# A change to a kernel

A Trainium2 kernel in Tile. Each change is traced through the code before it is run; then its result is given, and at the end why.

## The inputs

From the reference program:

~~~python
D_MODEL = 1024
BATCH = 1
SEQ = 512
DEPTH = 1
DEC_BATCH = 1
DEC_SEQ = 1024
PAST_LEN = 128
GRID_W = 64
HGRN_HEADS = 4
HGRN_DK = 128
HGRN_DV = 128
HGRN_WIDTH = HGRN_HEADS * HGRN_DV
CHUNK = 64
NA_HEADS = 8
NA_DH = 64
NA_WIDTH = NA_HEADS * NA_DH
NA_KH_MAX = 8
NA_KW = 16
NA_QBLK = 16
NA_KBAND = 32
D_FF = 2816
EPS = 1e-6
IN_COLS = 5 * HGRN_WIDTH + 3 * NA_WIDTH
SPLITS = [HGRN_WIDTH, 2 * HGRN_WIDTH, 3 * HGRN_WIDTH, 4 * HGRN_WIDTH, 5 * HGRN_WIDTH,
          5 * HGRN_WIDTH + NA_WIDTH, 5 * HGRN_WIDTH + 2 * NA_WIDTH]
kernel_name = "hymba_hgrn2_natten_encoder"
_drawn_inputs = setup_inputs
def setup_inputs(seed: int = 0) -> dict:
    key = jax.random.key(seed)
    ks = jax.random.split(key, 14)
    n = jax.random.normal
    return {
        "x_prompt": n(ks[0], (BATCH, SEQ, D_MODEL), jnp.float32),
        "x_sample": n(ks[1], (DEC_BATCH, DEC_SEQ, D_MODEL), jnp.float32),
        "norm_mix_w": 1.0 + 0.1 * n(ks[2], (DEPTH, D_MODEL), jnp.float32),
        "w_in": n(ks[3], (DEPTH, D_MODEL, IN_COLS), jnp.float32) * D_MODEL ** -0.5,
        "hgrn_lb": 0.5 * n(ks[4], (DEPTH + 1, 2, HGRN_WIDTH), jnp.float32),
        "hgrn_gnorm_w": 1.0 + 0.1 * n(ks[5], (DEPTH, HGRN_DV), jnp.float32),
        "na_q_norm_w": 1.0 + 0.1 * n(ks[6], (DEPTH, NA_DH), jnp.float32),
        "na_k_norm_w": 1.0 + 0.1 * n(ks[7], (DEPTH, NA_DH), jnp.float32),
        "na_rpb": 0.1 * n(ks[8], (DEPTH, NA_HEADS, 2 * NA_KH_MAX - 1, 2 * NA_KW - 1), jnp.float32),
        "w_out": n(ks[9], (DEPTH, D_MODEL, D_MODEL), jnp.float32) * D_MODEL ** -0.5,
        "norm_ffn_w": 1.0 + 0.1 * n(ks[10], (DEPTH, D_MODEL), jnp.float32),
        "w_gate": n(ks[11], (DEPTH, D_MODEL, D_FF), jnp.float32) * D_MODEL ** -0.5,
        "w_up": n(ks[12], (DEPTH, D_MODEL, D_FF), jnp.float32) * D_MODEL ** -0.5,
        "w_down": n(ks[13], (DEPTH, D_FF, D_MODEL), jnp.float32) * D_FF ** -0.5,
    }
def setup_inputs(seed=0):
    import zlib
    import numpy as np
    out = dict(_drawn_inputs(seed))
    spreads = {}
    factors = {'hgrn_lb': 2.724, 'na_q_norm_w': 4.978, 'na_k_norm_w': 5.375, 'na_rpb': 5.641}
    for name, (base, spread) in spreads.items():
        noise = np.random.default_rng([zlib.crc32(name.encode()), seed]).standard_normal(out[name].shape)
        drawn = base * np.exp(spread * noise) if base else spread * noise
        out[name] = __import__('jax').numpy.asarray(drawn.astype(out[name].dtype))
    for name, factor in factors.items():
        out[name] = (out[name] * factor).astype(out[name].dtype)
    return out
~~~

## The kernel

This version passes the check below. Parts that the changes do not touch are left out, as marked.

~~~python
from contextlib import ExitStack
import concourse.bass as bass
import concourse.tile as tile
from concourse import mybir
from concourse.masks import make_identity
from concourse._compat import with_exitstack
F32 = mybir.dt.float32
F32R = mybir.dt.float32r
I32 = mybir.dt.int32
U8 = mybir.dt.uint8
AF = mybir.ActivationFunctionType
ALU = mybir.AluOpType
# ... lines 13 to 22 left out
LEVELS = [1, 2, 4, 8, 16, 32, 64]
# ... lines 24 to 28 left out
def cap(ap, off, dims):
    return bass.AP(tensor=ap.tensor, offset=ap.offset + off,
                   ap=[list(ap.ap[0])] + [list(d) for d in dims])
def dap(ap, off, dims):
    return bass.AP(tensor=ap.tensor, offset=ap.offset + off, ap=[list(d) for d in dims])
# ... lines 34 to 36 left out
def trunk(ctx, tc, x_p, x_s, xt_p, xt_s, nmw, w_in, lbw, gnw, qnw, knw, rpb, w_out, nfw, w_g, w_u, w_d,
# ... lines 38 to 42 left out
    X = {"s": x_s[0], "p": x_p[0]}
# ... lines 44 to 55 left out
    def mix_ps():
        return pm.tile([128, 512], F32, tag="pm", bufs=4, name="pm")
# ... lines 58 to 84 left out
    def load_w(src, shape):
        s = main.tile([128, 1024], F32, tag="wst", bufs=2, name="wst")
        w = main.tile([128, 2, 1024], F32R, tag="w", bufs=5, name="w")
        ld.dma_start(out=s.rearrange("p (a b) -> p a b", a=shape[0]), in_=src)
        last["act"] = act.copy(out=w[:, 0, :], in_=s)
# ... lines 90 to 92 left out
    def norm_t(load, wrow, pl, tag, bufs, sink, after=None, lag=1):
# ... lines 94 to 115 left out
        for g in range(2):
            ps = mix_ps()
# ... lines 118 to 121 left out
            last = act.copy(out=hi, in_=pv)
            if lo is not None:
                dve.tensor_tensor(out=lo, in0=pv, in1=f32(hi), op=ALU.subtract)
        if after is not None:
# ... lines 126 to 128 left out
    def mm_nat(xT, ts, ws, done):
        pss = {}
        for s, slot in enumerate(ws):
# ... lines 132 to 145 left out
    def mm_tr(ps, xT, w, t0=0, n=512):
# ... lines 147 to 176 left out
        while mix["credit"] >= 1:
            mix["credit"] -= 1
            if not micro():
                mix["credit"] = 0
    norms = {}
    def need(*keys):
        for k in keys:
            for _ in norms[k]:
                pass
    def finish():
        while micro():
            pass
        while extra:
            for _ in extra.pop():
                pass
    def set_mix(rate, window):
        def f():
            mix.update(rate=rate, window=window)
        return f
    def always():
        return True
    def w_nat(w, c0):
        return [lambda kk=kk: load_w(
            w[kk * 256:(kk + 1) * 256, c0:c0 + 512].rearrange("(k p) c -> p k c", p=128), (2, 512))
            for kk in range(4)]
    def w_tr(w, c0):
        return [lambda: load_w(w[:, c0:c0 + 128].rearrange("(k p) c -> p k c", p=128), (8, 128))]
    def in_nat_unit(b, c, hTs, groups, between):
        def done(t, ps):
            wide = b == "p" and c in (3, 4)
            ev = (n0 if wide else pls["actB"]).tile([128, 512], F32, tag="ev",
                                                    bufs=4 if wide else 2, name="ev")
            if b == "p":
                act.activation(out=ev, in_=ps, func=AF.Copy, scale=rs_p[:, t:t + 1])
            else:
                act.copy(out=ev, in_=ps)
            act.dma_start(out=dram[b, c][t * 128:t * 128 + 128, :], in_=ev)
        def run(ws):
            for ts in groups:
                if ts[0] == 4 and between is not None:
                    between()
                mm_nat(hTs[b], ts, ws, done)
        return run
    hgn = {"made": 0, "used": 0}
    def hgrn_units(b, h, hTs):
        H = T[b] // 512
        last = 4 * H - 1
        keep = []
        carry = {}
        sc = {}
        def gates(u, ps, i, g):
            pl = pls["hg_" + b]
            if i == 0:
                while hgn["made"] - hgn["used"] >= 2:
                    micro()
                hgn["made"] += 1
                thq = pl.tile([128, 512], F32, tag="tmp", bufs=2, name="thq")
                g["q"] = q = pl.tile([128, 512], F32, tag="q", bufs=2, name="q")
                if b == "p":
                    dve.tensor_tensor(out=q, in0=ps, in1=rows["p"], op=ALU.mult)
                    ps = q
                act.activation(out=thq, in_=ps, func=AF.Tanh, scale=0.5)
                dve.scalar_tensor_tensor(out=q, in0=thq, scalar=1.0, in1=ps, op0=ALU.add,
                                         op1=ALU.mult)
                g["F"] = pl.tile([128, 2, 512], F32, tag="F", bufs=2, name="F")
                return
            F, d = g["F"], i - 1
            if b == "p":
                dve.tensor_tensor(out=F[:, d, :], in0=ps, in1=rows["p"], op=ALU.mult)
                ps = F[:, d, :]
            act.activation(out=F[:, d, :], in_=ps, func=AF.Tanh, scale=0.5)
            j = d * 4 + h
            dve.tensor_scalar(out=F[:, d, :], in0=F[:, d, :], scalar1=c2[:, j:j + 1],
                              scalar2=c1[:, j:j + 1], op0=ALU.mult, op1=ALU.add)
        def half_mix(u, q, F):
            pl = pls["hg_" + b]
            KK = pl.tile([128, 2, 512], F32, tag="KK", bufs=2, name="KK")
            QQ = pl.tile([128, 2, 512], F32, tag="QQ", bufs=3, name="QQ")
            act.activation(out=KK, in_=F, func=AF.Copy, scale=-1.0, bias=1.0)
            dve.tensor_tensor(out=QQ[:, 0, :], in0=F[:, 1, :], in1=q, op=ALU.mult)
# ... lines 257 to 323 stand in the diff
                         .rearrange("(c p) e -> p c e", p=128))
            Kn = pl.tile([128, 2, 512], F32, tag="Kn", bufs=1, name="Kn")
            U = []
            given = [[c for c in range(4) if 4 * u + c != (last, 0)[d]] for d in range(2)]
            span = [slice(g[0] * 128, g[-1] * 128 + 128) for g in given]
            for d in range(2):
                ps = mix_ps()
                for c in given[d]:
                    cs = slice(c * 128, c * 128 + 128)
                    pe.transpose(ps[:, cs], KK[:, d, cs], ident)
                act.copy(out=Kn[:, d, span[d]], in_=ps[:, span[d]])
            yield
            for d in range(2):
                ps = mix_ps()
                for c in given[d]:
                    cs = slice(c * 128, c * 128 + 128)
                    pe.matmul(ps[:, cs], lhsT=Kn[:, d, cs], rhs=v[:, c, :], start=True, stop=True)
                U.append(ps)
            if u < H - 1:
                Ub = pl.tile([128, 512], F32, tag="Ub", bufs=1, name="Ub")
                act.copy(out=Ub[:, span[1]], in_=U[1][:, span[1]])
                U[1] = Ub
            def state(d, g, uc):
                s_, U_, tot_ = uc
                prev = g - 1 if d == 0 else g + 1
                Un = U_[:, (prev % 4) * 128:(prev % 4) * 128 + 128]
                out = s_[:, (g % 4) * 128:(g % 4) * 128 + 128]
                before = carry.get((d, prev))
                if before is None:
                    act.copy(out=out, in_=Un)
                else:
                    dve.scalar_tensor_tensor(out=out, in0=before,
                                             scalar=tot_[:, d, prev % 4:prev % 4 + 1], in1=Un,
                                             op0=ALU.mult, op1=ALU.add)
                carry[d, g] = out
            sc[u] = {"U": U, "tot": tot,
                     0: pl.tile([128, 512], F32, tag="S0", bufs=2, name="S0")}
            for c in range(4):
                g = 4 * u + c + 1
                if g > last:
                    break
                if g % 4 == 0:
                    nxt = pl.tile([128, 128], F32, tag="S0n", bufs=1, name="S0n")
                    state(0, g, (nxt, U[0], tot))
                else:
                    state(0, g, (sc[u][0], U[0], tot))
            keep.append((A, QQ, v))
            yield
            if u == H - 1:
                outs = []
                for uu in range(H - 1, -1, -1):
                    sc[uu][1] = pl.tile([128, 512], F32, tag="S1", bufs=2, name="S1")
                    for c in range(3, -1, -1):
                        g = 4 * uu + c
                        if g == last:
                            continue
                        src = sc[(g + 1) // 4]
                        state(1, g, (sc[uu][1], src["U"][1], src["tot"]))
                    outs.append((always, lambda uu=uu: out_half(uu)))
                queue[:0] = outs
        def out_half(u):
            pl = pls["hg_" + b]
            A, QQ, v = keep[u]
            hg = pl.tile([128, 4, 128], F32, tag="hg", bufs=2, name="hg")
            c0 = h * 128
            ld.dma_start(out=hg, in_=dram[b, 4][u * 512:u * 512 + 512, c0:c0 + 128]
                         .rearrange("(c p) e -> p c e", p=128))
            tg = pl.tile([128, 4, 128], F32, tag="tmp", bufs=2, name="tg")
            act.activation(out=tg, in_=hg, func=AF.Tanh, scale=0.5)
            dve.scalar_tensor_tensor(out=hg, in0=tg, scalar=1.0, in1=hg, op0=ALU.add, op1=ALU.mult)
            dve.tensor_tensor(out=hg, in0=hg, in1=cap(gw, 0, [[0, 4], [1, 128]]), op=ALU.mult)
            ps = mix_ps()
            for c in range(4):
                g = 4 * u + c
                cs = slice(c * 128, c * 128 + 128)
                jobs = [(A[:, c, :], v[:, c, :])]
                if (0, g) in carry:
                    jobs.append((QQ[:, 1, cs], carry[0, g]))
                if (1, g) in carry:
                    jobs.append((QQ[:, 0, cs], carry[1, g]))
                for i, (l, r) in enumerate(jobs):
                    pe.matmul(ps[:, cs], lhsT=l, rhs=r, start=i == 0, stop=i == len(jobs) - 1)
            yield
            sq = pl.tile([128, 512], F32, tag="tmp", bufs=2, name="sq")
            sm = pl.tile([128, 5, 4], F32, tag="hsm", bufs=2, name="sm")
            act.activation(out=sq, in_=ps, func=AF.Square)
            dve.tensor_reduce(out=sm[:, 0, :], in_=sq.rearrange("p (c e) -> p c e", c=4),
                              axis=AX.X, op=ALU.add)
            rsqrt(sm[:, 1, :], sm[:, 0, :], 4, 1.0 / 512, sm[:, 2:5, :])
            on = pl.tile([128, 4, 128], F32, tag="on", bufs=1, name="on")
            for c in range(4):
                dve.scalar_tensor_tensor(out=on[:, c, :], in0=ps[:, c * 128:c * 128 + 128],
                                         scalar=sm[:, 1, c:c + 1], in1=hg[:, c, :],
                                         op0=ALU.mult, op1=ALU.mult)
            yield
            po = mix_ps()
            for c in range(4):
                pe.transpose(po[:, c * 128:c * 128 + 128], on[:, c, :], ident)
            oT = pl.tile([128, 512], F32, tag="oT", bufs=1, name="oT")
            act.copy(out=oT, in_=po)
            act.dma_start(out=dram[b, "o", h][:, u * 512:u * 512 + 512], in_=oT)
            yield
        def run(ws):
            for u in range(H):
                g = {}
                for i in range(3):
                    p = dense_ps()
                    mm_tr(p, hTs[b][u], ws[i])
                    gates(u, p, i, g)
                queue.append((always, lambda u=u, g=g: half_mix(u, g["q"], g["F"])))
        return run
    def na_jobs(b):
        pl = pls["na_" + b]
        H = T[b] // 512
        nk = 384 if H == 2 else 256
        nch = nk // 128
        P, S = {}, {}
        bias = {(u, hh): pl.tile([128, 3, nk], F32, name=f"bias{u}{hh}")
                for u in range(H) for hh in range(2)} if H == 2 else None
        if H == 2:
            for bt in bias.values():
                pool.memset(bt, NEG)
        def raws(p):
            c0 = p * 128
            r = {}
            for i in (1, 0):
                for u in range(H):
                    r[u, i] = pl.tile([128, 4, 128], F32, tag="raw", bufs=4, name="raw")
                    ld.dma_start(out=r[u, i],
                                 in_=dram[b, 5 + i][u * 512:u * 512 + 512, c0:c0 + 128]
                                 .rearrange("(t p) c -> p t c", p=128))
            S["ss", p] = pl.tile([128, 5, 16 * H], F32, tag="nass", bufs=1, name="ss")
            P[p] = r
        def squares(p, i):
            for u in range(H):
                sq = pl.tile([128, 512], F32, tag="D", bufs=2, name="sq")
                act.activation(out=sq, in_=P[p][u, i].rearrange("p t c -> p (t c)"),
                               func=AF.Square)
                o = (u * 2 + i) * 8
                dve.tensor_reduce(out=S["ss", p][:, 0, o:o + 8],
                                  in_=sq.rearrange("p (n c) -> p n c", c=64),
                                  axis=AX.X, op=ALU.add)
        def root(p):
            ss = S["ss", p]
            rsqrt(ss[:, 1, :], ss[:, 0, :], 16 * H, 1.0 / 64, ss[:, 2:5, :])
        def scaled(p, u, i):
            rv = P[p][u, i].rearrange("p t (h d) -> p (t h) d", h=2)
            o = (u * 2 + i) * 8
            dve.tensor_tensor(out=rv, in0=rv, in1=cap(S["ss", p], 16 * H + o, [[1, 8], [0, 64]]),
                              op=ALU.mult)
            dd = pl.tile([128, 4, 2, 64], F32, tag="D", bufs=2, name="dd")
            dve.tensor_tensor(out=dd, in0=P[p][u, i].rearrange("p t (h d) -> p t h d", h=2),
                              in1=cap(qkw, i * 64, [[0, 4], [0, 2], [1, 64]]), op=ALU.mult)
            S["dd", p, u, i] = dd
        def turned(p, u, i):
            ps = mix_ps()
            dd = S.pop(("dd", p, u, i))
            for t in range(4):
                pe.transpose(ps[:, t * 128:t * 128 + 128],
                             dd[:, t, :, :].rearrange("p h d -> p (h d)"), ident)
            return ps
        def keys(p, u):
            if u == 0:
                for hh in range(2):
                    S["k", p, hh] = pl.tile([128, T[b]], F32R, tag="KS", bufs=4, name="KS")
            ps = turned(p, u, 1)
            for hh in range(2):
                k = S["k", p, hh][:, u * 512:u * 512 + 512]
                own, other = slice(hh * 64, hh * 64 + 64), slice(64 - hh * 64, 128 - hh * 64)
                act.copy(out=k[own], in_=ps[own])
                dve.tensor_tensor(out=k[other], in0=ps[own], in1=f32(k[own]), op=ALU.subtract)
        def queries(p, u):
            ps = turned(p, u, 0)
            for hh in range(2):
                own, other = slice(hh * 64, hh * 64 + 64), slice(64 - hh * 64, 128 - hh * 64)
                q = pl.tile([128, 2, 512], F32R, tag="QT", bufs=4, name="q")
                pv = cap(ps[own], 0, [[16, 4], [64, 8], [1, 16]])
                qh = q[own, 0, :].rearrange("p (j r c) -> p j r c", j=4, r=8)
                ql = q[own, 1, :].rearrange("p (j r c) -> p j r c", j=4, r=8)
                act.copy(out=qh, in_=pv)
                dve.tensor_tensor(out=ql, in0=pv, in1=f32(qh), op=ALU.subtract)
                act.copy(out=q[other], in_=f32(q[own]))
# ... lines 506 to 528 left out
        def step(n):
            if n >= 2:
                p, u, j = tiles[n - 2]
                back = mix_ps()
# ... lines 533 to 541 left out
            if 1 <= n <= len(tiles):
                pr = S.pop(("pr", n - 1))
                turn = []
                for hh in range(2):
                    if H == 1:
                        pp = mix_ps()[:, :512] if hh == 0 else turn[0]
                        o = hh * 256
                    else:
                        pp = back if hh == 0 and n >= 2 else mix_ps()
# ... lines 551 to 555 left out
            if n < len(tiles):
# ... lines 557 to 559 left out
                for hh in range(2):
                    q = S["q", p, u, hh]
                    if H == 1:
                        ps = logits[0] if hh else mix_ps()
                        logits.append(ps)
                        ps = ps[:, hh * 256:hh * 256 + 256]
                    else:
                        ps = mix_ps()[:, :nk]
                        logits.append(ps)
                    kv = cap(S["k", p, hh], k0 * 64 + BANDS[j], [[64, nk // 32], [1, 32]])
# ... lines 570 to 572 left out
            if 1 <= n <= len(tiles):
                if H == 1:
                    pT = pl.tile([128, 512], F32, tag="pT", bufs=2, name="pT")
                    act.copy(out=pT, in_=turn[0])
                    S["pT", n - 1] = [pT[:, hh * 256:hh * 256 + 256] for hh in range(2)]
                else:
                    S["pT", n - 1] = []
                    for hh in range(2):
                        pT = pl.tile([128, nk], F32, tag="pT", bufs=2, name="pT")
                        act.copy(out=pT, in_=turn[hh])
                        S["pT", n - 1].append(pT)
            if n >= 2:
                p, u, j = tiles[n - 2]
                if j == 0:
                    S["on"] = pl.tile([128, 512], F32, tag="on", bufs=1, name="on")
                act.copy(out=S["on"].rearrange("p (r j c) -> p j r c", r=8, j=4)[:, j],
                         in_=po.rearrange("p (r c) -> p r c", r=8))
                if j == 3:
                    act.dma_start(out=dram[b, "o", 4 + p][:, u * 512:u * 512 + 512], in_=S["on"])
# ... lines 592 to 683 left out
    def drive(units, ahead=2):
        ready = {}
        def load(i):
            if i < len(units) and i not in ready:
                ready[i] = [f() for f in units[i][0]]
        for i, (_, run, before, after) in enumerate(units):
            for a in range(ahead + 1 if i else 1):
                load(i + a)
            if before is not None:
                before()
# ... lines 694 to 696 left out
            if after is not None:
# ... lines 698 to 702 left out
    mk = cst.tile([128, 160], U8, name="mk")
# ... lines 704 to 720 left out
    def constants(pl):
        mf, lb, rp = raw["mf"], raw["lb"], raw["rp"]
        dve.tensor_copy(out=mk, in_=mf)
# ... lines 724 to 760 left out
    rows = {}
    def stats(b, rs, sm, pl, tag, bufs, queue_, ahead):
        n = T[b] // 128
        xs_ = []
        for i in range(n + ahead):
            if i < n:
                x = pl.tile([128, D], F32, tag=tag, bufs=bufs, name="xq")
                queue_.dma_start(out=x, in_=X[b][i * 128:i * 128 + 128, :])
# ... lines 769 to 777 left out
    def row_of(rs, t0, pl):
        ps = mix_ps()
        for t in range(4):
            pe.matmul(ps[:, t * 128:t * 128 + 128], lhsT=cap(rs, t0 + t, [[0, 128]]), rhs=ident,
                      start=True, stop=True)
        row = pl.tile([128, 512], F32, name="row")
        act.copy(out=row, in_=ps)
        return row
    def staged(b, u, kk, pool_, tag, bufs):
        t = pool_.tile([128, D], F32, tag=tag, bufs=bufs, name="xt")
        ld.dma_start(out=t.rearrange("p (k t) -> p k t", k=2),
                     in_=XT[b][kk * 256:kk * 256 + 256, u * 512:u * 512 + 512]
                     .rearrange("(k p) t -> p k t", p=128))
        return t.rearrange("p (k t) -> p k t", k=2)
    def norm_p(kk):
        if kk == 0:
            hT["p"] = [act_tiles("hp", "actB")]
        x = staged("p", 0, kk, n0, "xt", 4)
        for k in (2 * kk, 2 * kk + 1):
# ... lines 797 to 800 left out
    def norm_rest():
        sm = n0.tile([128, 5, 4], F32, name="sm")
        xq = []
        for t in range(4):
            x = n0.tile([128, D], F32, tag="xt", bufs=4, name="xq")
            st.dma_start(out=x, in_=X["p"][t * 128:t * 128 + 128, :])
# ... lines 807 to 815 left out
    def load_rows():
        rows["p"] = row_of(rs_p, 0, pls["hg_p"])
    def normed(u, pool_, row, xpool, tag, bufs):
        hT["s"][u] = act_tiles(f"hs{u}", pool_)
        for kk in range(4):
            x = staged("s", u, kk, xpool, tag, bufs)
            yield
            for k in (2 * kk, 2 * kk + 1):
# ... lines 824 to 828 left out
    def norm_s():
        hT["s"] = [None, None]
        def work():
            rows["rs"] = rs = cst.tile([128, 8], F32, name="rs_s")
# ... lines 833 to 835 left out
            row = row_of(rs, 0, pls["rows"])
# ... lines 837 to 847 left out
    def open_pool(name, side="right"):
        def f():
            stacks[name] = ExitStack()
            pls[name] = new_pool(stacks[name], name, side=side)
        return f
    def close_pool(name):
        stacks[name].close()
# ... lines 855 to 859 left out
    def load_hs1():
        def work():
            row = row_of(rows["rs"], 4, pls["na_p"])
            yield from normed(1, "actB", row, pls["na_p"], "xt", 2)
# ... lines 864 to 870 left out
    def load_oT(b, where, pl, tag, bufs):
        oT.setdefault(b, [])
        for u, w in where:
            a = act_tiles(f"o{b}{u}", w)
            for k in range(8):
# ... lines 876 to 878 left out
                act.copy(out=a[0][:, k, :], in_=s)
# ... lines 880 to 882 left out
    def load_x(b):
        xs[b] = []
        for t in range(T[b] // 128):
            x = pls["x1_" + b].tile([128, D], F32, tag="x1", bufs=T[b] // 128, name="x1")
            ld.dma_start(out=x, in_=X[b][t * 128:t * 128 + 128, :])
# ... lines 888 to 933 left out
    def gate_units_p():
        us, first, pair = [], [], []
# ... lines 936 to 961 left out
        for f in range(NFF):
            us.append([w_tr(w_g, f * 128) + w_tr(w_u, f * 128), gu(f), None, None])
        return us
    def store_g(j, c0, n, A, pl):
        S = {k: pl.tile([128, 512], F32, tag="S", bufs=3, name="S")[:, :n]
             for k in ("S1", "S3", "S2", "S4")}
        pool.tensor_tensor(out=S["S1"], in0=A["A21"], in1=A["A22"], op=ALU.add)
        pool.tensor_tensor(out=S["S3"], in0=A["A11"], in1=A["A21"], op=ALU.subtract)
        pool.tensor_tensor(out=S["S2"], in0=S["S1"], in1=A["A11"], op=ALU.subtract)
        pool.tensor_tensor(out=S["S4"], in0=A["A12"], in1=S["S2"], op=ALU.subtract)
        for k in ASIDE:
            (act if k in ("A11", "A22") else st).dma_start(out=g_d[k][j][:, c0:c0 + n],
                                                           in_={**A, **S}[k])
    def split(dst, src):
        act.copy(out=dst[0], in_=src)
        dve.tensor_tensor(out=dst[1], in0=src, in1=f32(dst[0]), op=ALU.subtract)
    def three(ps, l, r, start, stop, more=False):
        for i, (a, b_) in enumerate(((0, 0), (0, 1), (1, 0))):
            pe.matmul(ps, lhsT=l[a], rhs=r[b_], start=start and i == 0, stop=stop and i == 2,
                      skip_group_check=more)
    def gate_s():
        raw = {(u, g): h2["s", u][g] for u in range(2) for g in range(2) if ("s", u) in h2}
        A = {}
        def place(name, where):
            if where == "x1_s":
                o = [pls[where].tile([128, 2, 512], F32R, tag="x1", bufs=8, name=f"op{name}")
                     for _ in range(4)]
                A[name] = [[t[:, 0, :], t[:, 1, :]] for t in o]
            else:
                o = pls[where].tile([128, 2, 4, 512], F32R, name=f"op{name}",
                                    **({} if where == "aop" else {"tag": "actT", "bufs": 2}))
                A[name] = [[o[:, i, k, :] for i in range(2)] for k in range(4)]
                whole[name] = o
        whole = {}
        def fill(name, src, ts=slice(0, 512), step=1):
            for k in range(0, 4, step):
                if step == 1:
                    split([h[:, ts] for h in A[name][k]], src[:, k, ts])
                else:
                    ks = slice(k, k + step)
                    split([whole[name][:, i, ks, ts] for i in range(2)], src[:, ks, ts])
# ... lines 1003 to 1009 left out
        def weights(wsrc, j):
# ... lines 1011 to 1017 left out
            B = {"11": r[0][:, 0], "12": r[0][:, 1], "21": r[1][:, 0], "22": r[1][:, 1]}
            def sub(o, x, y):
                pool.tensor_tensor(out=o, in0=x, in1=y, op=ALU.subtract)
            def give(n):
# ... lines 1022 to 1035 left out
                src = B[{"P1": "11", "P2": "21", "P3": "22", "P4": "21", "P5": "12", "P6": "T2",
# ... lines 1037 to 1039 left out
                split(d, src)
                return d
            return give
        left = {"P1": "A11", "P2": "A12", "P3": "S4", "P4": "A22", "P5": "S1", "P6": "S2",
# ... lines 1044 to 1053 left out
        def product(ps, n, w, more):
            for k in range(4):
                three(ps, [w[i][:, k, :] for i in range(2)], A[left[n]][k], k == 0 and not more,
                      k == 3, more)
        ps, first_b = {}, {}
        def blocks(w, *names):
            if w not in first_b:
                first_b[w] = weights((w_g, w_u)[w], 0), {}
            give, got = first_b[w]
            for n in names:
                got[n] = give(n)
        def begin(c, w, f):
            ps[c, w] = f()
            for i, l in enumerate("12"):
                o, r = A["A" + c[0] + l], first_b[w][1][l + c[1]]
# ... lines 1069 to 1071 left out
        def start():
            place("A11", "x1_s")
            fill("A11", raw[0, 0])
            blocks(0, "11")
            place("A12", "actR1")
            fill("A12", raw[0, 1])
            blocks(0, "21")
            place("A22", "actR1")
        def sums(ts, step):
            a11, a21, a22 = raw[0, 0], raw[1, 0], raw[1, 1]
            for k in range(0, 4, step):
                ks = slice(k, k + step)
                dve.tensor_tensor(out=a22[:, ks, ts], in0=a21[:, ks, ts], in1=a22[:, ks, ts],
                                  op=ALU.add)
        def sums2(ts, step):
            a11, a21, a22 = raw[0, 0], raw[1, 0], raw[1, 1]
            for k in range(0, 4, step):
                ks = slice(k, k + step)
                dve.tensor_tensor(out=a21[:, ks, ts], in0=a11[:, ks, ts], in1=a21[:, ks, ts],
                                  op=ALU.subtract)
                dve.tensor_tensor(out=a11[:, ks, ts], in0=a22[:, ks, ts], in1=a11[:, ks, ts],
                                  op=ALU.subtract)
        def run():
# ... lines 1095 to 1098 left out
            blocks(0, "12", "22")
# ... lines 1100 to 1104 left out
            blocks(1, "11", "21")
            need(("2", "s", 7))
            close_pool("xn_s")
            open_pool("aop", "left")()
# ... lines 1109 to 1111 left out
            blocks(1, "12", "22")
# ... lines 1113 to 1117 left out
            for w in range(2):
                begin("21", w, mix_ps)
# ... lines 1120 to 1123 left out
            for w in range(2):
                begin("22", w, mix_ps)
            place("S3", "x1_s")
            fill("S3", a21)
            for k in range(0, 4, 2):
                ks = slice(k, k + 2)
                dve.tensor_tensor(out=a12[:, ks, :], in0=a12[:, ks, :], in1=a11[:, ks, :],
# ... lines 1131 to 1135 left out
            open_pool("ev1")()
# ... lines 1137 to 1143 left out
            def taken(w, c, p, add=None):
                o = tmp("G", 4) if w else tmp("sg", 4)
                src = p if add is None else plus(o, p, add)
                if w == 0:
                    sg[c] = o
                    th = tmp("th", 1)
                    act.activation(out=th, in_=src, func=AF.Tanh, scale=0.5)
                    dve.scalar_tensor_tensor(out=o, in0=th, scalar=1.0, in1=src, op0=ALU.add,
# ... lines 1152 to 1154 left out
                dve.scalar_tensor_tensor(out=o, in0=sg[c], scalar=0.5, in1=src, op0=ALU.mult,
                                         op1=ALU.mult)
            for w in range(2):
                for c in ("11", "12", "21", "22"):
                    taken(w, "A" + c, ps[c, w])
            store_g(0, 0, 512, G, ev)
            bank = {"P1": "X", "P2": "X", "P4": "W", "P6": "Y", "P7": "Y", "P5": "Z", "P3": "Z"}
            for j, w, n in order:
# ... lines 1163 to 1166 left out
                if n in ("P1", "P4", "P6", "P5"):
                    ps[x] = dense_ps() if x[0] in "XY" else mix_ps()
                p = ps[x]
                product(p, n, ready.pop(0), n in ("P2", "P7", "P3"))
                if n == "P1":
                    s[1, w] = tmp("s1", 2)
                    act.copy(out=s[1, w], in_=p)
# ... lines 1174 to 1190 left out
        got = {}
# ... lines 1192 to 1203 left out
    def down_all():
        pl = pls["ph2"]
# ... lines 1206 to 1234 left out
        def prep(n):
# ... lines 1236 to 1247 left out
            src = [b11, b21, t2 if i == 2 else None, t3, b21, b11, bs.get("B22")][i]
# ... lines 1249 to 1252 left out
            split(bo, src)
            split(ao, a)
            ready[n] = ao, bo
        banks = [[dense_ps] * 4 + [mix_ps] * 2, [mix_ps] * 2 + [dense_ps] * 4,
                 [mix_ps] * 4 + [dense_ps] * 2]
        place = [("s", q, q + 4) for q in range(4)] + [("p", q, q + 2) for q in range(2)]
        def x1(q, r, c):
            b, *ts = place[q]
            x = pl.tile([128, 512], F32, tag="x", bufs=4, name="x")
            ld.dma_start(out=x, in_=x1_d[b][ts[r] * 128:ts[r] * 128 + 128, c * 512:c * 512 + 512])
            return x
        def out(q, r, c, ps, add):
            b, *ts = place[q]
            y = pl.tile([128, 512], F32, tag="y", bufs=4, name="y")
            dve.tensor_tensor(out=y, in0=ps, in1=add, op=ALU.add)
            act.dma_start(out=Y[b][ts[r] * 128:ts[r] * 128 + 128, c * 512:c * 512 + 512], in_=y)
        s1 = [pl.tile([128, 512], F32, name=f"s1_{q}") for q in range(Q)]
        u2 = [pl.tile([128, 512], F32, name=f"u2_{q}") for q in range(Q)]
        u3 = [pl.tile([128, 512], F32, name=f"u3_{q}") for q in range(Q)]
        def plus(a, x):
            pool.tensor_tensor(out=a, in0=a, in1=x, op=ALU.add)
        def taken(i, q, ps):
            if i == 0:
                act.copy(out=s1[q], in_=ps)
            elif i == 1:
                out(q, 0, 0, ps, x1(q, 0, 0))
            elif i in (2, 3):
                u = (u2, u3)[i - 2][q]
                dve.tensor_tensor(out=u, in0=ps, in1=s1[q], op=ALU.add)
                plus(u, x1(q, i - 2, 1))
                if i == 3:
                    plus(s1[q], x1(q, 1, 0))
            elif i == 4:
                out(q, 1, 0, ps, s1[q])
            else:
                out(q, 6 - i, 1, ps, (u3, u2)[i - 5][q])
        for n in range(4):
            load(n)
        ready.update(gate["down"])
        pss = None
        for n, (i, j) in enumerate(steps):
            load(n + 4)
            prep(n + 2)
            if j == 0 and (i == 0 or order[i][1] != order[i - 1][1]):
                pss = [f() for f in banks[order[i][1]]]
                fresh = True
            ao, bo = ready.pop(n)
            for q in range(Q):
                three(pss[q], [ao[k][:, q * 128:q * 128 + 128] for k in range(2)], bo,
                      j == 0 and fresh, j == NP - 1, order[i][0] not in ("A11", "S2", "S1"))
                if j == NP - 1:
                    taken(i, q, pss[q])
            if j == 0:
                fresh = False
    def close(name):
        return lambda: close_pool(name)
    def before(us, i, *fs):
        us[i][2] = chain(*(([us[i][2]] if us[i][2] else []) + list(fs)))
        return us
    def after(us, i, *fs):
        us[i][3] = chain(*fs)
        return us
    def weave(a, b_):
        r = []
        for x, y in zip(a, b_):
            r += [x, y]
        return r + a[len(b_):] + b_[len(a):]
    early, first_w = {}, {}
    def note():
        first_w.update(last)
    def with_x(kk, f):
        def g():
            norm_p(kk)
            w = f()
            if kk == 1:
                early.update(last)
            return w
        return g
    ps = mix_ps()
    for i in range(WARM):
        pe.transpose(ps[:, i % 4 * 128:i % 4 * 128 + 128], ident, ident)
    units = [in_unit("p", 3), in_unit("p", 4)]
    units[0][0] = [with_x(kk, f) for kk, f in enumerate(units[0][0])]
    units[1][0] = [(lambda f=f, kk=kk: (f(), note())[0] if kk == 1 else f())
                   for kk, f in enumerate(units[1][0])]
    before(units, 0, norm_rest, lambda: load_constants(n0))
    before(units, 1, norm_consts)
# ... lines 1340 to 1346 stand in the diff
                    lambda: na_jobs("p"), set_mix(0.7, 1))
# ... lines 1348 to 1354 stand in the diff
    before(us, 0, finish, close("hg_s"), open_pool("na_s"), lambda: na_jobs("s"),
                    set_mix(0.48, 1))
    before(us, 2, open_pool("ffn_p", "left"))
    units += us
    def late():
        finish()
        close_pool("na_s")
        for n in ("tp", "actR1", "actR2"):
            open_pool(n)()
        load_oT("s", [(0, "actR1"), (1, "actR2")], "tp", "wst", 2)
    def later():
        open_pool("araw")()
        open_pool("xn_s")()
    before(us, -4, late)
    us = before(out_units("s", [None, None]), 0, close("ffn_p"), close("xn_p"), close("x1_p"),
                stack_m.close, open_pool("x1_s", "left"), later, lambda: load_x("s"))
    units += us
    def tail(ws):
        need(("2", "s", 5))
        gate["run"]()
        for n in ("ev1", "actR2", "actR1", "tp", "aop", "x1_s"):
            close_pool(n)
        open_pool("bo")()
        open_pool("ph2", "left")()
        down_all()
        close_pool("ph2")
        close_pool("bo")
    units.append([[], tail, None, None])
    drive(units)
_INS = ['x_prompt', 'x_sample', 'xt_prompt', 'xt_sample', 'norm_mix_w', 'w_in', 'hgrn_lb', 'hgrn_gnorm_w', 'na_q_norm_w',
        'na_k_norm_w', 'na_rpb', 'w_out', 'norm_ffn_w', 'w_gate', 'w_up', 'w_down']
_OUTS = [(1, 512, 1024), (1, 1024, 1024)]
def level_masks():
    import numpy as np
    s, t = np.arange(128) % 32, np.arange(32)
    return np.stack([(s[:, None] // (2 * h) == t[None, :] // (2 * h)) &
                     (s[:, None] // h != t[None, :] // h) for h in LEVELS[:-2]], 1)\
        .astype(np.float32).reshape(128, -1)
def build(inputs):
    import numpy as _np
    import concourse.bacc as _bacc
    nc = _bacc.Bacc("TRN2", target_bir_lowering=False, num_devices=1)
    arrays, args = {}, []
    inputs = dict(inputs)
    for b in ("prompt", "sample"):
        inputs["xt_" + b] = _np.asarray(inputs["x_" + b])[0].T
    inputs["norm_mix_w"] = _np.asarray(inputs["norm_mix_w"])[0].reshape(NK, 128).T
    for name in _INS:
        a = _np.ascontiguousarray(inputs[name])
        arrays[f"in_{name}_dram"] = a
        args.append(nc.dram_tensor(f"in_{name}_dram", a.shape, mybir.dt.from_np(a.dtype),
                                   kind="ExternalInput").ap())
    m = level_masks()
    arrays["level_masks"] = m
    args.append(nc.dram_tensor("level_masks", m.shape, F32, kind="ExternalInput").ap())
    for i, shape in enumerate(_OUTS):
        args.append(nc.dram_tensor(f"out_{i}_dram", shape, F32, kind="ExternalOutput").ap())
    with tile.TileContext(nc) as tc:
        trunk(tc, *args)
    return nc, arrays
def kernel(**inputs):
    from concourse.bass_utils import run_bass_kernel_spmd as _run
    nc, arrays = build(inputs)
    r = _run(nc, [arrays], core_ids=[0])
    return tuple(r.results[0][f"out_{i}_dram"] for i in range(len(_OUTS)))
~~~

## The check

Each version is built for the chip and then run in the instruction-level simulator with its race detector on. The run must end, and the outputs must be finite and agree with the reference within bounds. A version can fail by a data race, a semaphore race, a deadlock, NaN or inf, wrong values, a read of memory that it has not written, or a refusal by the build. The simulator fills memory that was never written with NaN and refuses most reads of bytes that still belong to an earlier tile. Tile gives a tile its slot at its first write; tiles of one tag take their slots in the order in which the code first writes them, while other ready work may be reordered; a deadlock over slots is found when the kernel is built. The race detector takes semaphore waits and drains, with what follows from them, as order. Queue order serves between TensorE's matmuls and transposes, except in the row-tile case below; on another engine it does not order a compute instruction's write after an earlier compute instruction's read, whatever the distance. It also counts as data races, when nothing orders them, two engines on one PSUM bank and 32-partition quadrant, reads included; two matmuls from different row tiles of one tiling mode into one bank and quadrant; and two Pool instructions in which different Q7 cores both read or both write the same 16 partitions, the cores being counted from each operand's start partition. A wait on an engine's compute instruction covers its earlier compute instructions. Most reads of SBUF or PSUM bytes last written under another tensor's name are refused, padding included.

## Change 1, to the kernel above

~~~diff
--- before.py
+++ after.py
@@ -257,67 +257,83 @@
             dve.tensor_tensor(out=QQ[:, 1, :], in0=F[:, 0, :], in1=q, op=ALU.mult)
             ks = pl.tile([128, 512], F32, tag="khat", bufs=4, name="ks")
             dve.tensor_tensor(out=ks, in0=KK[:, 0, :], in1=KK[:, 1, :], op=ALU.add)
-            def khat(hh):
+            def half_of(X, hh):
                 kh = pl.tile([128, 512], F32, tag="khat", bufs=4, name="kh")
                 act.copy(out=cap(kh, 0, [[2 * hh, 256 // hh], [hh, 2], [1, hh]]),
-                         in_=cap(KK, 0, [[2 * hh, 256 // hh], [512 + hh, 2], [1, hh]]))
+                         in_=cap(X, 0, [[2 * hh, 256 // hh], [512 + hh, 2], [1, hh]]))
                 return kh
-            kh = khat(1)
             A0 = pl.tile([128, 128], F32, tag="A0", bufs=2, name="A0")
             A = pl.tile([128, 4, 128], F32, tag="A", bufs=3, name="A")
-            def blocks(n, lhsT, rhs):
-                ps = mix_ps()
+            def blocks(ps, n, lhsT, rhs):
                 for c in range(4):
                     for i in range(0, 128, n):
-                        pe.matmul(ps[i:i + n, c * n:c * n + n],
-                                  lhsT=lhsT[:, c * 128 + i:c * 128 + i + n],
+                        pe.matmul(ps[i:i + n, c * n:c * n + n], lhsT=lhsT(c * 128 + i),
                                   rhs=rhs(c * 128 + i), start=True, stop=True)
-                return ps
+            def level(ps, hh, kh, qh):
+                if hh < 32:
+                    def part(X, kept):
+                        if kept is not None:
+                            return lambda o: kept[:, o:o + 32]
+                        return lambda o: cap(X, o, [[2 * hh, 16 // hh], [512 + hh, 2], [1, hh]])
+                    blocks(ps, 32, part(KK, kh), part(QQ, qh))
+                    return
+                if kh is not None:
+                    blocks(ps, hh, lambda o: kh[:, o:o + hh],
+                           lambda o: qh[:, o + hh:o + 2 * hh] if o % (2 * hh) == 0
+                           else qh[:, o - hh:o])
+                else:
+                    blocks(ps, hh, lambda o: KK[:, 0 if o % (2 * hh) == 0 else 1, o:o + hh],
+                           lambda o: QQ[:, 1, o + hh:o + 2 * hh] if o % (2 * hh) == 0
+                           else QQ[:, 0, o - hh:o])
+            def decay(hh, tot):
+                nb, n = 256 // hh, 512 // hh
+                kk = cap(KK, 0, [[512 + hh, 2], [2 * hh, nb], [1, hh]])
+                dve.tensor_tensor(out=kk, in0=kk, in1=cap(tot, 1, [[n - 1, 2], [2, nb], [0, hh]]),
+                                  op=ALU.mult)
+                qb = cap(QQ, 0, [[2 * hh, nb], [1, hh]])
+                dve.tensor_tensor(out=qb, in0=qb, in1=cap(tot, n + 1, [[2, nb], [0, hh]]),
+                                  op=ALU.mult)
+                qf = cap(QQ, 512 + hh, [[2 * hh, nb], [1, hh]])
+                dve.tensor_tensor(out=qf, in0=qf, in1=cap(tot, 0, [[2, nb], [0, hh]]),
+                                  op=ALU.mult)
+                nt = pl.tile([128, 2, nb], F32, tag=f"tot{LEVELS.index(hh)}",
+                             bufs=3 if hh == 64 else 2, name="nt")
+                dve.tensor_tensor(out=nt, in0=cap(tot, 0, [[n, 2], [2, nb]]),
+                                  in1=cap(tot, 1, [[n, 2], [2, nb]]), op=ALU.mult)
+                return nt
+            def picked(hh, src):
+                dve.copy_predicated(out=A0.rearrange("p (c t) -> p c t", c=4),
+                                    mask=cap(mk, LEVELS.index(hh) * 32, [[0, 4], [1, 32]]),
+                                    data=src.rearrange("p (c t) -> p c t", c=4))
             def placed(n, src, other):
                 for i in range(0, 128, n):
                     j = i ^ n if other else i
                     act.copy(out=A[i:i + n, :, j:j + n],
                              in_=src[i:i + n].rearrange("p (c t) -> p c t", c=4))
             yield
-            ps = blocks(32, ks, lambda o: q[:, o:o + 32])
+            ps = mix_ps()
+            blocks(ps, 32, lambda o: ks[:, o:o + 32], lambda o: q[:, o:o + 32])
+            level(ps[:, 128:], 1, None, None)
             act.copy(out=A0, in_=ps[:, :128])
+            tot = decay(1, F)
+            hgn["used"] += 1
+            picked(1, ps[:, 128:256])
+            for hh in (2, 8, 32):
+                kh, qh = half_of(KK, hh), half_of(QQ, hh)
+                tot = decay(hh, tot)
+                yield
+                ps = mix_ps()
+                level(ps, hh, kh, qh)
+                level(ps[:, 128:], 2 * hh, None, None)
+                tot = decay(2 * hh, tot)
+                if hh < 32:
+                    picked(hh, ps[:, :128])
+                    picked(2 * hh, ps[:, 128:256])
+                else:
+                    placed(32, A0, False)
+                    placed(32, ps[:, :128], True)
+                    placed(64, ps[:, 128:384], True)
             yield
-            tot = F
-            for li, hh in enumerate(LEVELS):
-                nb, n = 256 // hh, 512 // hh
-                if hh < 32:
-                    ps = blocks(32, kh, lambda o: cap(QQ, o, [[2 * hh, 16 // hh], [512 + hh, 2],
-                                                              [1, hh]]))
-                else:
-                    ps = blocks(hh, kh, lambda o: QQ[:, 1, o + hh:o + 2 * hh]
-                                if o % (2 * hh) == 0 else QQ[:, 0, o - hh:o])
-                kk = cap(KK, 0, [[512 + hh, 2], [2 * hh, nb], [1, hh]])
-                dve.tensor_tensor(out=kk, in0=kk, in1=cap(tot, 1, [[n - 1, 2], [2, nb], [0, hh]]),
-                                  op=ALU.mult)
-                if hh < 64:
-                    kh = khat(2 * hh)
-                nt = pl.tile([128, 2, nb], F32, tag=f"tot{li}", bufs=3 if hh == 64 else 2,
-                             name="nt")
-                dve.tensor_tensor(out=nt, in0=cap(tot, 0, [[n, 2], [2, nb]]),
-                                  in1=cap(tot, 1, [[n, 2], [2, nb]]), op=ALU.mult)
-                qb = cap(QQ, 0, [[2 * hh, nb], [1, hh]])
-                dve.tensor_tensor(out=qb, in0=qb, in1=cap(tot, n + 1, [[2, nb], [0, hh]]),
-                                  op=ALU.mult)
-                qf = cap(QQ, 512 + hh, [[2 * hh, nb], [1, hh]])
-                dve.tensor_tensor(out=qf, in0=qf, in1=cap(tot, 0, [[2, nb], [0, hh]]),
-                                  op=ALU.mult)
-                if hh < 32:
-                    dve.copy_predicated(out=A0.rearrange("p (c t) -> p c t", c=4),
-                                        mask=cap(mk, li * 32, [[0, 4], [1, 32]]),
-                                        data=ps[:, :128].rearrange("p (c t) -> p c t", c=4))
-                else:
-                    placed(hh, ps[:, :4 * hh], True)
-                    if hh == 32:
-                        placed(32, A0, False)
-                tot = nt
-                if hh == 1:
-                    hgn["used"] += 1
-                yield
             v = pl.tile([128, 4, 128], F32, tag="v", bufs=3, name="v")
             c0 = h * 128
             ld.dma_start(out=v, in_=dram[b, 3][u * 512:u * 512 + 512, c0:c0 + 128]
@@ -1340,7 +1356,7 @@
     h, n = head_units("p"), {c: in_unit("p", c) for c in (5, 6, 7)}
     us = [h[0], h[1], n[5], h[2], h[3], n[6], n[7]]
     units += before(us, 0, finish, close("n0"), open_pool("hg_p"), load_rows,
-                    open_pool("rows", "left"), norm_s, set_mix(0.75, 2))
+                    open_pool("rows", "left"), norm_s, set_mix(0.6, 2))
     h0, h1 = by_four("s")
     us = [in_unit("s", 3, None, rest_hs1), in_unit("s", 4), in_unit("s", 5, [h0])]
     units += before(us, 0, finish, close("rows"), close("hg_p"), open_pool("na_p"), load_hs1,
@@ -1348,7 +1364,7 @@
     h, n = head_units("s"), {5: in_unit("s", 5, [h1]), 6: in_unit("s", 6)}
     n[7] = in_unit("s", 7, None, lambda: load_oT("p", [(0, "actM")], "actB", "ev", 2))
     us = [h[0], n[5], h[1], h[2], n[6], h[3], n[7]]
-    units += before(us, 0, finish, close("na_p"), open_pool("hg_s"), set_mix(0.75, 2))
+    units += before(us, 0, finish, close("na_p"), open_pool("hg_s"), set_mix(0.6, 2))
     us = before(out_units("p", ["actM"]), 0, actB.close, open_pool("x1_p", "left"),
                 open_pool("xn_p", "left"), lambda: load_x("p"))
     us += gate_units_p()
~~~

### Trace

**Step 1. The diff in order.**
- `khat(hh)` becomes `half_of(X, hh)`, tag "khat" (bufs=4), now used on KK and on QQ. The early `khat(1)` copy is gone.
- `blocks` takes `ps` from the caller, and `lhsT` becomes a function of the offset.
- `level`, `decay` and `picked` are new. `level` reads kept copies or KK/QQ in place. `decay` holds the old in-place multiplies and the `tot{..}` tiles. `picked` holds the `copy_predicated` into A0.
- Two levels share one "pm" bank, at columns 0:128 and from 128. There are fewer yields, and `hgn["used"] += 1` moves.
- Two `set_mix` rates go from 0.75 to 0.6, window still 2.

**Step 2. Do the kept copies hold what the old operands held?** `half_of` writes position 2·hh·b + hh·s + j from X at 2·hh·b + (512+hh)·s + j. First halves of a block thus come from X[:,0] and second halves from X[:,1], in natural order. For QQ the old rhs was `cap(QQ, o, [[2 * hh, 16 // hh], [512 + hh, 2], [1, hh]])`, the same choice. With hh=2, `qh[:, o:o+32]` at o=0 gives QQ0[0,1], QQ1[2,3], and so on, as before. With hh=32, o=0 uses `qh[:, 32:64]`, a second half and so QQ[:,1]; o=32 uses `qh[:, 0:32]`, which is QQ[:,0]. Both agree with the removed lambda.

**Step 3. The in-place form.** Level 1 uses dims [2,16],[513,2],[1,1]. At o=0, s=0 it reads KK at 0, 2, 4…, and at s=1 it reads 513, 515…, interleaved as columns 0, 1, 2…. The largest o is 3·128+96=480, so the last address is 480+30+513=1023, inside the 1024-element row. Level 4 gives [8,4],[516,2],[1,4], ending at 480+24+516+3=1023. Level 16 gives [32,1],[528,2],[1,16], ending at 480+528+15=1023. Level 64 takes `KK[:, 0 if o % 128 == 0 else 1, o:o+64]` against QQ[:,1] or QQ[:,0] of the other half, which equals the old kh content. All of these stay in their partition, with dim 0 the partition step.

**Step 4. Is a level taken after too many or too few decays?** Order: level 1 on raw KK/QQ, `decay(1, F)`, copies at 2, `decay(2)`, yield, level 2 from the copies, level 4 from KK/QQ, `decay(4)`, copies at 8, `decay(8)`, yield, levels 8 and 16, `decay(16)`, copies at 32, `decay(32)`, yield, levels 32 and 64, `decay(64)`. Each level sees exactly the decays of the smaller ones, since the copies precede the decay of their own level. The in-place writes come after PE reads of the same tiles, and Tile tracks those. The expressions for kk, qb, qf and nt are unchanged; only nt moves after qb and qf, and it reads only `tot`. `tot{index}` keeps its bufs, and the final `tot` is [128,2,4] as the state code indexes it.

**Step 5. PSUM.** Step 1's bank has 0:128 from `ks`·q and 128:256 from level 1. Each has 4×4 matmuls of 32 partitions × 32 columns, so every byte read is written. In the last pair, 0:128 holds level 32 and 128:384 holds level 64 (4×64). Each matmul is `start=True, stop=True`. The Trainium skill's PSUM page says a first matmul clears the bits of the bank in its quadrants but not the data, so the earlier level's values survive and nothing accumulates. The contraction is 128 rows for all, so there is one row tile; only column tiles differ, and queue order serves.

Do two engines meet in the bank? After level 1, `act.copy(out=A0, in_=ps[:, :128])` and the DVE `picked(1, ps[:, 128:256])` touch one bank. Both also write A0, so the overlap on A0 orders them, and the same tile's bank tracking does too. The next pairs are read by DVE alone, and the last by ScalarE alone.

**Step 6. A0 and A.** Masks are `LEVELS.index(hh) * 32`: 0, 32, 64, 96, 128 for 1 to 16, ending at 160, the width of mk. `placed(32, A0, False)` fills diagonal 32-blocks, `placed(32, …, True)` the i^32 blocks, and `placed(64, ps[:, 128:384], True)` splits 256 into 4×64 for the i^64 blocks. For partitions 0:32 the columns are 0:32, 32:64 and 64:128. A is whole before `out_half` reads it.

**Step 7. Can "khat" with four slots deadlock?** One unit holds across yields `ks`; then kh2, qh2; then kh8, qh8; then kh32, qh32. Inside a step the next pair is written after the last pair's readers: level 2's matmuls are emitted before the copies at 8. So one unit needs two slots at a yield, and two units (window 2) need four. Unit B at its first compute step, beside A's two: `ks` holds slot three, kh2 takes four, and qh2 waits for `ks`, whose matmuls are already issued. Nothing in the wait depends on later ScalarE work. With uneven advance, a freed slot is one of the advancing unit's own, provided slots come from a free pool. How `micro` picks units is left out, so a third open unit is not shown either way.

**Step 8. Other slots.** KK (2), QQ (3), A (3), A0 (2) and v (3) keep lifetimes from the same first writes to the same last reads, in fewer steps. In `half_mix`, `ps` is taken and drained within one step, so only U banks cross yields there, as before. `used` rises after the last emitted reads of q (`ks`·q) and F (`decay(1, F)`), so a gate that sees made−used below 2 gets slots with issued readers. Ub (1) is next written by the following head's unit, which starts later than the reader and has as many stages; the exact gap hangs on the unseen `micro`.

**Step 9. Operand legality.** The moving operand already took this three-dim pattern. What is new is a stationary fp32 operand with three free dims (16×2×1=32 columns). The SBUF page describes operands as start plus step/count pairs up to 4-D, and reports stationary reads with a later step as working. The fast-weight step limit concerns non-fp32. Steps 513 to 528 fit 16 bits. `half_of(QQ, …)` is a ScalarE SBUF copy with the same dims as KK's. Slicing `ps[:, 128:]` again is ordinary AP slicing, as `placed` already sliced `ps[:, :4 * hh]`.

**Step 10. The rates.** `set_mix(0.6, 2)` only changes how often `micro` runs. `finish` drains queue and `extra` before pools close, and the gates loop calls `micro` as needed.

**Step 11. Weighing.** No index, decay order or bank fault appears. The leftover risks are a slot cycle through the unseen scheduler and a builder refusal of the three-dim stationary operand. The riskiest new access is level 4's in-place read of KK after `decay(2)`; `kh, qh = half_of(KK, hh), half_of(QQ, hh)` standing before `tot = decay(hh, tot)` closes it, because level 2 then needs no undecayed KK. The forecast is a pass.

Verdict before the run: it passes the check (chance of passing: 83 in 100).

### Result

The version was refused by the build.

~~~text
AssertionError: matmul: the stationary operand (lhsT) lowers to [[1024, 128], [2, 16], [513, 2]], which must be a [K, M] pattern with exactly one free dimension (got 3 dims including the partition dim); slice or rearrange lhsT so its free dims merge (the compiler back end: "RHS AP can only have one free dimension")
  line 166, in micro: next(g)
  line 316, in half_mix: level(ps[:, 128:], 1, None, None)
  line 278, in level: blocks(ps, 32, part(KK, kh), part(QQ, qh))
  line 270, in blocks: pe.matmul(ps[i:i + n, c * n:c * n + n], lhsT=lhsT(c * 128 + i),
~~~

## Trying a fix

The message says that a stationary operand may have one free dimension, and that level 1's has two: `[2, 16], [513, 2]`, after the partition entry `[1024, 128]`. They come from `cap(X, o, [[2 * hh, 16 // hh], [512 + hh, 2], [1, hh]])` with hh=1, the unit dimension dropped. The call `level(ps[:, 128:], 1, None, None)` passes no kept copy, so `part(KK, kh)` hands this pattern to `lhsT`. Levels 4 and 16, through `level(ps[:, 128:], 2 * hh, None, None)`, would meet the same refusal; level 64 slices one run. Step 9 took the pattern as legal. A repair must pack KK at these three levels, after the smaller decays and before their own. Inside `level`, one place serves all three; QQ, the moving operand, can stay in place.

~~~diff
--- before.py
+++ after.py
@@ -276,4 +276,6 @@
                             return lambda o: kept[:, o:o + 32]
                         return lambda o: cap(X, o, [[2 * hh, 16 // hh], [512 + hh, 2], [1, hh]])
+                    if kh is None:
+                        kh = half_of(KK, hh)
                     blocks(ps, 32, part(KK, kh), part(QQ, qh))
                     return
~~~

`kh[:, o:o + 32]` has one free dimension, and each copy stands before its level's `decay`. The new risk is the four "khat" slots. The extra copy comes after the last readers of the unit's `ks` or kept pair are emitted, and its own readers follow before the next pair, so a unit still holds at most two and two units four. A third open unit in the unseen `micro`, or a later fault hidden by the refusal, remains possible; a pass is likely. Chance of passing: 84 in 100.

The patched version passed the check.

The run confirms that a packed KK copy at levels 1, 4 and 16 passes the check; the patched version was not run on a chip. The patch cures the fault for the check. It gives up the in-place KK read at those levels; QQ there and both operands at level 64 stay in place. Each copy now shares a step with its matmuls; it could stand before the `yield`, at the price of another "khat" slot held across it, which was not tried with the four slots.

## Why change 1 failed

For a plain matmul like this one (no `perf_mode=DoubleRow`), the matmul builder requires a stationary operand whose free dimensions merge into one; the rule comes from the refusal itself. Before the change, `khat(...)` staged KK for every level and `blocks` sliced the copy as one run, `lhsT[:, c * 128 + i:c * 128 + i + n]`. The strided `cap(QQ, ...)` stood on `rhs`, where it was accepted and still is.

On a chip. The build refuses this version, so no program exists and nothing reaches a chip.

The trace in hindsight. Step 9 went wrong. It named the right operand, "a stationary fp32 operand with three free dims (16×2×1=32 columns)", then closed it on the generic start-plus-steps layout and the SBUF page's reads "with a later step". Its three counts the pattern as written; two free dims remain after the unit one drops, still one too many. That page does list the stationary operand (bfloat16) among the measured reads with a later step; for this build the message decides.

What the printed code offered was a contrast in the levels' matmuls: a strided view for QQ below level 32, and always a staged copy for KK. A copy kept for one operand only was a sign to ask whether the two sides obey the same rule. Step 3 showed the addresses to be in range, which is correct but does not bear on how many free dims `lhsT` may have. Step 11 listed the refusal as a leftover risk, yet named the order of the level 4 read as the riskiest access.

To carry over. When a change feeds a plain matmul's `lhsT` (no `perf_mode=DoubleRow`) from a strided view, as by dropping a staging copy, reduce that view to its non-unit free dims and require that they merge into one. The same pattern accepted on `rhs` proves nothing for `lhsT`.
